# A change to a kernel

A Trainium2 kernel in Tile. Each change is traced through the code before it is run; then its result is given, and at the end why.

## The reference

~~~python
import jax, jax.numpy as jnp
from jax import lax
import numpy as np
D_MODEL = 2048
BATCH = 1
SEQ = 512
DEPTH = 1
D_A = D_MODEL // 2
HEAD_SIZE = 64
N_HEADS_A = D_A // HEAD_SIZE
LORA_W = 64
LORA_A = 64
D_B = D_MODEL // 2
CONV_GROUPS = 16
CONV_WIDTH = 3
N_BRANCH = 2
RMS_EPS = 1e-6
GN_EPS = 64e-5
COLS_A = 3 * D_A + LORA_W + LORA_A
OFF_ZA = COLS_A
OFF_B = OFF_ZA + D_A
OFF_GATE = OFF_B + 4 * D_B
N_IN = OFF_GATE + N_BRANCH * D_MODEL
kernel_name = "hybrid_rwkv7_shortconv_gated_merge"
def rms_norm(x, g):
    xf = x.astype(jnp.float32)
    y = xf * lax.rsqrt(jnp.mean(xf * xf, axis=-1, keepdims=True) + RMS_EPS)
    return (y * g.astype(jnp.float32)).astype(x.dtype)
def shift_time(u, n):
    return jnp.pad(u, ((0, 0), (n, 0), (0, 0)))[:, : u.shape[1]]
def wkv7_scan(r, decay, k, v, kk, b):
    def step(S, inp):
        r_t, w_t, k_t, v_t, kk_t, b_t = inp
        sa = jnp.einsum('bhvk,bhk->bhv', S, -kk_t)
        S = (S * w_t[:, :, None, :]
             + sa[..., None] * b_t[:, :, None, :]
             + v_t[..., None] * k_t[:, :, None, :])
        y_t = jnp.einsum('bhvk,bhk->bhv', S, r_t)
        return S, y_t
    xs = (jnp.swapaxes(r, 0, 1), jnp.swapaxes(decay, 0, 1), jnp.swapaxes(k, 0, 1),
          jnp.swapaxes(v, 0, 1), jnp.swapaxes(kk, 0, 1), jnp.swapaxes(b, 0, 1))
    bsz, _, nh, n = r.shape
    S0 = jnp.zeros((bsz, nh, n, n), jnp.float32)
    _, y = lax.scan(step, S0, xs)
    return jnp.swapaxes(y, 0, 1)
def rwkv7_mix(pa, w0, w2, a0, a2, k_k, k_a, r_k, lnx_g, lnx_b):
    bsz, t, _ = pa.shape
    pa = pa.astype(jnp.float32)
    r = pa[..., :D_A]
    k = pa[..., D_A:2 * D_A]
    v = pa[..., 2 * D_A:3 * D_A]
    xw = pa[..., 3 * D_A:3 * D_A + LORA_W]
    xa = pa[..., 3 * D_A + LORA_W:]
    f = lambda p: p.astype(jnp.float32)
    w_log = -jax.nn.softplus(-(f(w0) + jnp.tanh(xw) @ f(w2))) - 0.5
    decay = jnp.exp(-jnp.exp(w_log))
    a = jax.nn.sigmoid(f(a0) + xa @ f(a2))
    hs = (bsz, t, N_HEADS_A, HEAD_SIZE)
    kk = (k * f(k_k)).reshape(hs)
    kk = kk / jnp.maximum(jnp.sqrt(jnp.sum(kk * kk, axis=-1, keepdims=True)), 1e-12)
    k = k * (1.0 + (a - 1.0) * f(k_a))
    r_h, k_h, v_h = r.reshape(hs), k.reshape(hs), v.reshape(hs)
    b_h = kk * a.reshape(hs)
    y = wkv7_scan(r_h, decay.reshape(hs), k_h, v_h, kk, b_h)
    mu = jnp.mean(y, axis=-1, keepdims=True)
    var = jnp.mean(jnp.square(y - mu), axis=-1, keepdims=True)
    y = ((y - mu) * lax.rsqrt(var + GN_EPS)).reshape(bsz, t, D_A) * f(lnx_g) + f(lnx_b)
    bonus = jnp.sum(r_h * k_h * f(r_k), axis=-1, keepdims=True) * v_h
    return y + bonus.reshape(bsz, t, D_A)
def short_conv_mix(pb, conv_w):
    bg = pb[..., :D_B]
    cg = pb[..., D_B:2 * D_B]
    hb = pb[..., 2 * D_B:]
    u = cg * hb
    y = conv_w[0] * shift_time(u, 2) + conv_w[1] * shift_time(u, 1) + conv_w[2] * u
    return bg * y
def setup_inputs(seed: int = 0) -> dict:
    key = jax.random.key(seed)
    ks = jax.random.split(key, 24)
    L, D = DEPTH, D_MODEL
    nrm = lambda k, s, sc: jax.random.normal(k, s, jnp.float32) * sc
    return {
        "x": nrm(ks[0], (BATCH, SEQ, D), 1.0),
        "c": nrm(ks[1], (BATCH, D), 1.0),
        "ada_w": nrm(ks[2], (L, D, 3 * D), 0.5 * D ** -0.5),
        "ada_b": nrm(ks[3], (L, 3 * D), 0.01),
        "pre_gain": 1.0 + nrm(ks[4], (L, D), 0.05),
        "post_gain": 1.0 + nrm(ks[5], (L, D), 0.05),
        "w_in": nrm(ks[6], (L, D, N_IN), D ** -0.5),
        "mu_shift": jax.random.uniform(ks[7], (L, COLS_A), jnp.float32),
        "w0": nrm(ks[8], (L, D_A), 1.0),
        "w2": nrm(ks[9], (L, LORA_W, D_A), 0.5 * LORA_W ** -0.5),
        "a0": nrm(ks[10], (L, D_A), 0.5),
        "a2": nrm(ks[11], (L, LORA_A, D_A), 0.5 * LORA_A ** -0.5),
        "k_k": 0.85 + nrm(ks[12], (L, D_A), 0.05),
        "k_a": 1.0 + nrm(ks[13], (L, D_A), 0.05),
        "r_k": nrm(ks[14], (L, N_HEADS_A, HEAD_SIZE), 0.1),
        "lnx_gain": 1.0 + nrm(ks[15], (L, D_A), 0.05),
        "lnx_bias": nrm(ks[16], (L, D_A), 0.01),
        "conv_w": nrm(ks[17], (L, CONV_WIDTH, D_B), CONV_WIDTH ** -0.5),
        "p_a": nrm(ks[18], (L, D_A, D), D_A ** -0.5),
        "p_b": nrm(ks[19], (L, D_B, D), D_B ** -0.5),
        "w_out": nrm(ks[20], (L, D, D), D ** -0.5),
    }
def reference(x, c, ada_w, ada_b, pre_gain, post_gain, w_in, mu_shift, w0, w2, a0, a2,
              k_k, k_a, r_k, lnx_gain, lnx_bias, conv_w, p_a, p_b, w_out):
    D = D_MODEL
    c_act = jax.nn.silu(c)
    for l in range(DEPTH):
        mod = c_act @ ada_w[l] + ada_b[l]
        shift = mod[:, None, :D]
        scale = mod[:, None, D:2 * D]
        gate = mod[:, None, 2 * D:]
        h = rms_norm(x, pre_gain[l]) * (1.0 + scale) + shift
        proj = h @ w_in[l]
        pa = proj[..., :COLS_A]
        pa = pa + (shift_time(pa, 1) - pa) * mu_shift[l]
        z_a = proj[..., OFF_ZA:OFF_B]
        pb = proj[..., OFF_B:OFF_B + 3 * D_B]
        z_b = proj[..., OFF_B + 3 * D_B:OFF_GATE]
        g_a = proj[..., OFF_GATE:OFF_GATE + D]
        g_b = proj[..., OFF_GATE + D:]
        y_a = rwkv7_mix(pa, w0[l], w2[l], a0[l], a2[l], k_k[l], k_a[l], r_k[l],
                        lnx_gain[l], lnx_bias[l]).astype(x.dtype)
        y_a = (y_a * jax.nn.silu(z_a)) @ p_a[l]
        y_b = (short_conv_mix(pb, conv_w[l]) * jax.nn.silu(z_b)) @ p_b[l]
        m = jax.nn.sigmoid(g_a) * y_a + jax.nn.sigmoid(g_b) * y_b
        o = m @ w_out[l]
        x = x + gate * rms_norm(o, post_gain[l])
    return x
_drawn_inputs = setup_inputs
def setup_inputs(seed=0):
    import zlib
    import numpy as np
    out = dict(_drawn_inputs(seed))
    spreads = {}
    factors = {'ada_b': 4.421,
     'post_gain': 3.69,
     'w2': 3.985,
     'k_k': 36.959,
     'k_a': 4.656,
     'lnx_gain': 6.495,
     'lnx_bias': 51.062}
    for name, (base, spread) in spreads.items():
        noise = np.random.default_rng([zlib.crc32(name.encode()), seed]).standard_normal(out[name].shape)
        drawn = base * np.exp(spread * noise) if base else spread * noise
        out[name] = __import__('jax').numpy.asarray(drawn.astype(out[name].dtype))
    for name, factor in factors.items():
        out[name] = (out[name] * factor).astype(out[name].dtype)
    return out
~~~

## The kernel

This version passes the check below. Parts that the changes do not touch are left out, as marked.

~~~python
import math
from contextlib import ExitStack
import concourse.bass as bass
import concourse.tile as tile
from concourse import mybir
from concourse._compat import with_exitstack
F32 = mybir.dt.float32
F32R = mybir.dt.float32r
I32 = mybir.dt.int32
AF = mybir.ActivationFunctionType
ALU = mybir.AluOpType
PSUM = bass.MemoryType.PSUM
DRAM = bass.MemoryType.DRAM
P = 128
T = 512
D = 2048
KT = D // P
DA = 1024
NP = DA // P
NH = 2
HS = 64
C = 64
NC = T // C
HB = C // 2
RMS_EPS = 1e-6
GN_EPS = 64e-5
NQ = D // T
NG4 = 4
DECAY = math.exp(-0.5)
MAGIC = 0x5F3759DF
HOP, SURE, SOON, SUM = 0.2, 0.8, 0.5, 0.35
PACE = 106.0
T_R, T_K, T_V, T_LORA, T_ZA, T_BG, T_CG, T_HB, T_ZB, T_GA, T_GB = 0, 8, 16, 24, 25, 33, 41, 49, 57, 65, 81
NT_IN = 97
PRM = {}
# ... lines 36 to 40 left out
NPRM = _n
NY = 3
NYC = 10
NM = 42
NGB, NGA = 16, 14
BANKS = dict(mm=2, pg=2, pc=2, py=1, sm=1)
NR = 4
NTMP = 7
RAW = 4
GROUPS = ((0, 1, 0, 4), (0, 2, 4, 16), (1, 1, 0, 4), (2, 2, 0, 16), (4, 2, 0, 12), (6, 2, 0, 12), (4, 4, 12, 16),
          (8, 4, 0, 12), (12, 4, 0, 12))
NX = 3
NFULL = 2
KREST = 8
NXY = 0
FIRST = (T_R, T_K, T_V, T_LORA) + tuple(t + i for i in range(NX) for t in (T_CG, T_HB, T_BG, T_ZB))
NADA = 6
NOPEN = 3
NSEQ = 2
COST = dict(c=2.36, m=1.1, h=1.0, hi=0.68, lo=1.35, dve=0.72, pool=1.35, rate=380e3, lag=2.2, begin=25.0, late=3.6,
            ahead=0.7)
ALL = {getattr(mybir.EngineType, e) for e in ("PE", "DVE", "Activation", "Pool", "SP")}
@with_exitstack
def trunk(ctx: ExitStack, tc: tile.TileContext, xT_d, x_d, prm_d, crow_d, ada1_d, ada2_d, rows_d, w_d, lora_d, pa_d, pb_d,
          wo_d, out_d):
    nc = tc.nc
    V, A, G, TE, S = nc.vector, nc.scalar, nc.gpsimd, nc.tensor, nc.sync
    cst = ctx.enter_context(tc.tile_pool(name="cst", bufs=1))
    hp = ctx.enter_context(tc.tile_pool(name="hp", bufs=1))
    wp = ctx.enter_context(tc.tile_pool(name="wp", bufs=1))
    ev = ctx.enter_context(tc.tile_pool(name="ev", bufs=1))
    yp = ctx.enter_context(tc.tile_pool(name="yp", bufs=NY))
    dp = ctx.enter_context(tc.tile_pool(name="dp", bufs=2, space=DRAM))
    psp = {"mm": ctx.enter_context(tc.tile_pool(name="psp", bufs=1, space=PSUM))}
    psp["pg"] = psp["mm"]
    def bank(tag, name, n=T):
        return psp[tag].tile([P, T], F32, tag=tag, bufs=BANKS[tag], name=name)[:, 0:n]
    def yslot(name, dt=F32, pool=yp):
        return pool.tile([P, T], dt, tag="ys", name=name)
    prm = cst.tile([P, NPRM], F32, name="prm")
    A.dma_start(prm, prm_d)
    def pc(name, i, n=1):
        o = PRM[name] + i
        return prm[:, o:o + n]
    ident = cst.tile([P, P], F32, name="ident")
    G.memset(ident, 1.0)
    G.affine_select(ident, ident, [[-1, P]], ALU.is_equal, 0.0, base=0, channel_multiplier=1)
    ones = cst.tile([P, C], F32, name="ones")
    G.memset(ones, 1.0)
    hsum = ev.tile([P, T], F32, tag="cv", bufs=1, name="hsum")[:, 0:P]
# ... lines 91 to 93 left out
    hsumr = cst.tile([P, P], F32R, name="hsumr")
    V.tensor_copy(hsumr, hsum)
    gmask = cst.tile([P, P], F32, name="gmask")
# ... lines 97 to 101 left out
    omu = cst.tile([P, 25], F32, name="omu")
    V.tensor_scalar(omu, pc("mu", 0, 25), -1.0, 1.0, ALU.mult, ALU.add)
    hw0 = cst.tile([P, 16], F32, name="hw0")
    V.tensor_scalar(hw0, pc("w0", 0, 16), 0.5, None, ALU.mult)
    oka = cst.tile([P, 8], F32, name="oka")
    V.tensor_scalar(oka, pc("ka", 0, 8), -1.0, 1.0, ALU.mult, ALU.add)
    def hslot(name, dt=F32R):
        return hp.tile([P, T], dt, tag="h", bufs=2 * KT, name=name)
    hH, hL = [None] * KT, [None] * KT
    def rsqrt(y, s, u, it=3):
        V.tensor_scalar(y.bitcast(I32), s.bitcast(I32), 1, None, ALU.logical_shift_right)
        V.tensor_scalar(y.bitcast(I32), y.bitcast(I32), -1, MAGIC, ALU.mult, ALU.add)
        for _ in range(it):
            V.tensor_tensor(u, y, y, ALU.mult)
            V.scalar_tensor_tensor(u, u, -0.5, s, ALU.mult, ALU.mult)
            V.scalar_tensor_tensor(y, u, 1.5, y, ALU.add, ALU.mult)
    def split(H, L, src, eng=G):
        A.activation(H, src, AF.Copy)
        eng.tensor_tensor(L, src, H.bitcast(F32), ALU.subtract)
    def quarter(src, name):
        raw = wp.tile([P, 4, P], F32, tag="raw", bufs=RAW, name=f"raw_{name}")
        S.dma_start(raw, src)
        H = wp.tile([P, 4, P], F32R, tag="wH", bufs=4, name=f"wH_{name}")
        L = wp.tile([P, 4, P], F32R, tag="wL", bufs=4, name=f"wL_{name}")
        split(H, L, raw)
        return H, L
    def three(ps, wH, wL, xH, xL, start, stop):
        TE.matmul(ps, wH, xH, start=start, stop=False)
        TE.matmul(ps, wH, xL, start=False, stop=False)
        TE.matmul(ps, wL, xH, start=False, stop=stop)
    def product(ps, src, rH, rL, name):
        n = len(rH)
        for q in range(n // 4):
            H, L = quarter(src(q), f"{name}_{q}")
            for i in range(4):
                k = 4 * q + i
                three(ps, H[:, i, :], L[:, i, :], rH[k], rL[k], k == 0, k == n - 1)
    cs = cst.tile([P, KT], F32, name="cs")
# ... lines 140 to 142 left out
    first = {}
    mixers = ExitStack()
    gp = mixers.enter_context(tc.tile_pool(name="gp", bufs=4))
    for i in range(1 + NX):
        g4 = gp.tile([P, 4, T], F32, tag="Gm", name=f"firsts{i}")
        first.update({t: g4[:, k, :] for k, t in enumerate(FIRST[4 * i:4 * i + 4])})
    yb_s = dp.tile([NP, P, T], F32, tag="yb", bufs=1, name="yb_s")
    with tc.tile_pool(name="ap", bufs=1) as ap, tc.tile_pool(name="psa", bufs=1, space=PSUM) as psa:
# ... lines 151 to 153 left out
        crow = ap.tile([P, D], F32, tag="ada", bufs=NADA, name="crow")[0:1, :]
        A.dma_start(crow, crow_d)
        ada, accs = {}, {}
        def fetch(j, parts=(0, 1)):
            for i in parts:
                ada[j, i] = ap.tile([P, D], F32, tag="ada", bufs=NADA, name=f"ada{j}_{i}")
                S.dma_start(ada[j, i], ada1_d[j, i])
# ... lines 161 to 167 left out
        def load():
            k0, n, ts = blocks[len(raws)]
            raw = wp.tile([P, 4, P], F32, tag="raw", bufs=RAW, name=f"fraw{k0}_{ts[0]}")
            ts = sorted(ts)
            step = ts[1] - ts[0] if n < 4 else 1
            S.dma_start(raw.rearrange("p (i k) c -> p i k c", k=n),
                        w_d[ts[0]:ts[-1] + 1:step, k0 // 4, :, k0 % 4:k0 % 4 + n, :].rearrange("i p k c -> p i k c"))
            raws.append((raw, {t: n * i for i, t in enumerate(ts)}))
        def halve():
            k0, n, ts = blocks[len(loaded)]
            raw, at = raws[len(loaded)]
            H = wp.tile([P, 4, P], F32R, tag="wH", bufs=4, name=f"fH{k0}_{ts[0]}")
            L = wp.tile([P, 4, P], F32R, tag="wL", bufs=4, name=f"fL{k0}_{ts[0]}")
            split(H, L, raw)
            loaded.append((H, L, at))
# ... lines 183 to 185 left out
        orow = ap.tile([P, P], F32, name="orow")[0:1, :]
        G.memset(orow, 1.0)
        ab1 = ap.tile([P, KT], F32, name="ab1")
        V.tensor_scalar(ab1, pc("ab", KT, KT), 1.0, None, ALU.add)
        V.tensor_tensor(ab1, ab1, pc("pre", 0, KT), ALU.mult)
        cth = ap.tile([P, D], F32, tag="ada", bufs=NADA, name="cth")[0:1, :]
        A.activation(cth, crow, AF.Tanh, scale=0.5)
        V.scalar_tensor_tensor(crow, cth, 1.0, crow, ALU.add, ALU.mult)
        csr = psa.tile([P, D], F32, name="csr")
        def columns(j, i):
            if i == 0:
                accs[j] = ap.tile([P, 2], F32, tag="acc", bufs=3, name=f"acc{j}")
            V.scalar_tensor_tensor(ada[j, i], ada[j, i], 0.5, csr, ALU.mult, ALU.mult, accum_out=accs[j][:, i:i + 1])
        xs, md = {}, {}
        def scales(j):
            md[j] = ap.tile([P, 2], F32, tag="md", bufs=3, name=f"md{j}")
            A.activation(md[j][:, 1:2], accs[j][:, 1:2], AF.Identity, bias=ab1[:, j:j + 1], scale=pc("pre", j))
            A.activation(md[j][:, 0:1], accs[j][:, 0:1], AF.Identity, bias=pc("ab", j))
        def modulate(j, rstd):
            xs[j] = ap.tile([P, T], F32, tag="t", bufs=3, name=f"xs{j}")
            V.scalar_tensor_tensor(xs[j], xT[j], md[j][:, 1:2], rstd, ALU.mult, ALU.mult)
            hH[j], hL[j] = hslot(f"hH{j}"), hslot(f"hL{j}")
            A.activation(hH[j], xs[j], AF.Identity, bias=md[j][:, 0:1])
        def lower(j):
            V.scalar_tensor_tensor(hL[j], xs.pop(j), md[j][:, 0:1], hH[j].bitcast(F32), ALU.add, ALU.subtract)
        pss = bank("mm", "pss")
        for k in range(KT):
            sq = ap.tile([P, T], F32, tag="t", bufs=3, name=f"sq{k}")
# ... lines 214 to 219 left out
        sums = ap.tile([P, T], F32, tag="t", bufs=3, name="sums")
# ... lines 221 to 225 left out
        ms = ap.tile([P, 3, 4], F32, name="ms")
        V.tensor_scalar(ms[:, 0], pst, 1.0 / (32 * D), RMS_EPS, ALU.mult, ALU.add)
        rsqrt(ms[:, 1], ms[:, 0], ms[:, 2])
        rsb = ap.tile([P, 4, P], F32, tag="t", bufs=3, name="rsb")
# ... lines 230 to 238 left out
        rstd = ap.tile([P, T], F32, name="rstd")
# ... lines 240 to 247 left out
        now = COST["begin"]
# ... lines 249 to 255 left out
        done, opened, units, at = 0, [], [], {}
        for b, (k0, n, ts) in enumerate(blocks):
            units += [(b, t, k0, n) for t in ts]
        left = {b: len(ts) for b, (_, _, ts) in enumerate(blocks)}
        def land(size):
            clk["dma"] = max(clk["dma"], now + COST["lag"]) + size / COST["rate"]
            return clk["dma"]
        def begins(e):
            w, j = e
            return max(clk["dve"], lands[j] if w[0] == "c" else at[e])
# ... lines 266 to 297 left out
        def evict(t, k0, ps):
# ... lines 299 to 306 left out
            else:
                c = ap.tile([P, T], F32, tag="s", bufs=3, name=f"fs{k0}_{t}")
# ... lines 309 to 313 left out
        while units or opened:
# ... lines 315 to 332 left out
            if u[5] == n:
                opened.remove(u)
                evict(t, k0, ps)
                left[b] -= 1
                while done < len(blocks) and left[done] == 0:
                    done += 1
        order.__exit__(None, None, None)
    psp["pc"] = psp["py"] = psp["sm"] = ctx.enter_context(tc.tile_pool(name="psq", bufs=1, space=PSUM))
    early = [("b", j, T_GB + j) for j in range(NGB)] + [("a", j, T_GA + j) for j in range(KT - NGA, KT)]
    gate_s = {e[:2]: k for k, e in enumerate(early)}
    th_s = dp.tile([len(early), P, T], F32, tag="th", bufs=1, name="th_s")
    ya_s = dp.tile([NP, P, T], F32, tag="ya", bufs=1, name="ya_s")
    za = {}
    with tc.tile_pool(name="rp", bufs=1) as rp, tc.manual_schedule(engines=ALL):
        now = 0.0
        busy = dict(DVE=0.0, ACT=0.0, POOL=0.0, DMA=0.0, port=0.0)
        sides = []
        def spend(t):
            nonlocal now
            now += t
        def run(eng, cost, f, *args, **kw):
            two = eng in ("POOL", "DVE2")
            e = eng[:3] if eng == "DVE2" else eng
            while busy[e] > now + SOON:
                yield busy[e] - SOON
            f(*args, **kw)
            busy[e] = max(now, busy[e], busy["port"] if two else 0.0) + cost
            if two:
                busy["port"] = busy[e]
            return busy[e] + HOP
        def fetch(size, out, src, fixed=1.9):
            S.dma_start(out, src)
            begin = max(now, busy["DMA"])
            busy["DMA"] = begin + size / 300.0
            return busy["DMA"] + fixed
        books = {tag: [[0.0] for _ in range(n)] for tag, n in BANKS.items()}
        def take(tag, name, n=T):
            while books[tag][0][0] is None or books[tag][0][0] > now:
                yield now + 0.25 if books[tag][0][0] is None else books[tag][0][0]
            books[tag].pop(0)
            book = [None]
            books[tag].append(book)
            return bank(tag, name, n), book
        def four(ps):
            return ps.rearrange("p (a b) -> p a b", a=4)
        def tmp(name, dt=F32):
            return rp.tile([P, T], dt, tag="t", bufs=NTMP, name=name)
        def c3(t):
            return t.rearrange("p (c t) -> p c t", c=NC)
        def two_products(ps, w, H, L):
            TE.matmul(ps, w, H, start=True, stop=False)
            TE.matmul(ps, w, L, start=False, stop=True)
            spend(0.46)
        def slow_rsqrt(eng, cost, y, v, u):
            yield from run("DVE", cost, V.tensor_scalar, y.bitcast(I32), v.bitcast(I32), 1, None, ALU.logical_shift_right)
            yield from run("DVE", cost, V.tensor_scalar, y.bitcast(I32), y.bitcast(I32), -1, MAGIC, ALU.mult, ALU.add)
            for _ in range(3):
                yield from run(eng, cost, V.tensor_tensor, u, y, y, ALU.mult)
                yield from run(eng, cost, V.scalar_tensor_tensor, u, u, -0.5, v, ALU.mult, ALU.mult)
                t = yield from run(eng, cost, V.scalar_tensor_tensor, y, u, 1.5, y, ALU.add, ALU.mult)
            return t
        halves = (slice(0, HS), slice(HS, P))
        hold, rkv, ops = {}, [dict() for _ in range(NP)], [dict() for _ in range(NP)]
        def lerp(dst, ps, i):
            m = ev.tile([P, T], F32, tag="th", bufs=1, name=f"lm{i}")
            t = yield from run("ACT", 0.68, A.activation, m, ps, AF.Copy, scale=pc("mu", i))
            yield t
            yield from run("DVE", 0.72, V.scalar_tensor_tensor, dst[:, 1:T], ps[:, 1:T], omu[:, i:i + 1], m[:, 0:T - 1],
                           ALU.mult, ALU.add)
            t = yield from run("DVE", 0.2, V.tensor_scalar, dst[:, 0:1], ps[:, 0:1], omu[:, i:i + 1], None, ALU.mult)
            return t
        def use_rkv(j, t, ps, book):
            if t // NP == 2:
                pad = rp.tile([P, T + 2 * C], F32, tag="v", bufs=2, name=f"v{t}")
                d = pad[:, C:C + T]
                yield from run("POOL", 0.16, G.memset, pad[:, 0:C], 0.0)
                yield from run("POOL", 0.16, G.memset, pad[:, C + T:], 0.0)
                rkv[j]["vpad"] = pad
            else:
                d = rp.tile([P, T], F32, tag="rk", bufs=2, name=f"rk{t}")
            book[0] = yield from lerp(d, ps, t)
            yield book[0]
            rkv[j]["rkv"[t // NP]] = d
        def evac_z(ps, book, name):
            th = ev.tile([P, T], F32, tag="th", bufs=1, name=f"th_{name}")
            yield (yield from run("ACT", 0.62, A.activation, th, ps, AF.Tanh, scale=0.5))
            o = yslot(name)
            book[0] = yield from run("DVE", 0.69, V.scalar_tensor_tensor, o, th, 1.0, ps, ALU.add, ALU.mult)
            return o
        def use_cg(i, ps, book):
            cg = ev.tile([P, T], F32, tag="cv", bufs=1, name=f"cg{i}")
            book[0] = yield from run("ACT", 0.62, A.activation, cg, ps, AF.Copy)
            hold["cg", i] = cg
        def use_hb(i, ps, book):
            u = ev.tile([P, T], F32, tag="u", bufs=1, name=f"u{i}")
            book[0] = yield from run("DVE", 0.69, V.tensor_tensor, u, ps, hold.pop(("cg", i)), ALU.mult)
            yield book[0]
            v = ev.tile([P, T], F32, tag="cv", bufs=1, name=f"cv{i}")
            yield (yield from run("ACT", 0.73, A.activation, v, u, AF.Copy, scale=pc("cw", 16 + i)))
            yield from run("DVE2", 0.72, V.scalar_tensor_tensor, v[:, 1:T], u[:, 0:T - 1], pc("cw", 8 + i), v[:, 1:T],
                           ALU.mult, ALU.add)
            yield from run("DVE2", 1.0, V.scalar_tensor_tensor, v[:, 2:T], u[:, 0:T - 2], pc("cw", i), v[:, 2:T],
                           ALU.mult, ALU.add)
            hold["cv", i] = v
        def use_bg(i, ps, book):
            book[0] = yield from run("DVE", 0.69, V.tensor_tensor, hold["cv", i], ps, hold["cv", i], ALU.mult)
        def use_zb(i, ps, book):
            yb = yield from evac_z(ps, book, f"yb{i}")
            t = yield from run("DVE2", 0.7, V.scalar_tensor_tensor, yb, hold.pop(("cv", i)), 0.5, yb, ALU.mult, ALU.mult)
            yield t
            fetch(256, yb_s[i], yb)
        def use_conv(i, t, f, ps, book):
            if i < NX:
                book[0] = yield from run("DVE", 0.69, V.tensor_tensor, first[t], ps, first[t], ALU.add)
                yield book[0]
                ps, book = first[t], [None]
            yield from f(i, ps, book)
            if i < NX and f is use_zb:
                at["extra"] += 1
        def use_za(j, ps, book):
            za[j] = yield from evac_z(ps, book, f"za{j}")
        def use_gate(k, ps, book):
            th = yslot(f"th{k}")
            book[0] = yield from run("ACT", 0.62, A.activation, th, ps, AF.Tanh, scale=0.5)
            yield book[0]
            fetch(256, th_s[k], th)
        USES = ((T_CG, use_cg), (T_HB, use_hb), (T_BG, use_bg), (T_ZB, use_zb))
        due = []
        def uses():
            while True:
                while not due:
                    yield now + 0.3
                due[0][0] = max(due[0][0], now)
                yield due[0][0]
                yield from due.pop(0)[1]
        keep = rp.tile([P, NC // 4, C], F32, name="keep")
        laH = [rp.tile([P, T], F32R, name=f"laH{i}") for i in range(2)]
        laL = rp.tile([P, T], F32R, name="laL")
        wz = rp.tile([P, 2, P], F32R, name="wz")
        BKs = [rp.tile([P, NC, 2, P], F32, name="BK0"), None]
        GG = rp.tile([P, 2, NC, P], F32, name="GG0")
        XB = rp.tile([P, NC, P], F32, name="XB")
        SB = rp.tile([P, 2, P], F32, name="SB")
        UB = rp.tile([P, P], F32, name="UB")
        rooms = {}
        def zeros():
            yield from run("POOL", 0.2, G.memset, keep, 1.0)
            yield from run("POOL", 0.2, G.memset, keep[:, :, 0:1], 0.0)
            for z, t in ((BKs[0], 1.9), (XB, 1.0), (SB, 0.3), (UB, 0.2)):
                yield from run("POOL", t, G.memset, z, 0.0)
            at["zeros"] = 1
        def room_of(name, zero=False):
            if name not in rooms:
                rooms[name] = gp.tile([P, 2, NC, P], F32, tag="Gm", name=name)
                if zero:
                    yield (yield from run("POOL", 1.0, G.memset, rooms[name][:, 0], 0.0))
            return rooms[name][:, 0], rooms[name][:, 1]
# ... lines 490 to 501 left out
                yield from run("POOL", 1.3, G.tensor_tensor, laL[b, :], la[b, :], laH[i][b, :].bitcast(F32), ALU.subtract)
# ... lines 503 to 508 left out
        def lowrank(ps, w, i):
            TE.matmul(ps, w, laH[i], start=True, stop=False)
            TE.matmul(ps, wz[:, i], laL, start=False, stop=True)
            spend(0.46)
        def prepare(j, got, out):
            n = f"_{j}"
            wa = rp.tile([P, 2, P], F32R, tag="wa", name="wa" + n)
# ... lines 516 to 523 left out
                t = yield from run("POOL", 0.46, G.tensor_tensor, wa[o, i], raw[o, 0, i], raw[o, 1, i], ALU.subtract)
# ... lines 525 to 533 left out
            yield from run("DVE", 0.55, V.tensor_scalar, lw, lw, -0.5 * DECAY, -0.5 * DECAY, ALU.mult, ALU.add)
# ... lines 535 to 540 left out
            dec = rp.tile([P, NC, C + 1], F32, tag="dec", name="dec" + n)
# ... lines 542 to 545 left out
            end = rp.tile([P, NC], F32, tag="end", bufs=3, name="end" + n)
            yield from run("ACT", 0.22, A.activation, end.unsqueeze(2), dec[:, :, C:C + 1], AF.Copy)
            yield from run("DVE", 0.55, V.tensor_scalar, a, a, 0.5, 0.5, ALU.mult, ALU.add)
# ... lines 549 to 555 left out
            yield SURE + (yield from run("POOL", 1.3, G.tensor_tensor, sL, sq, sH.bitcast(F32), ALU.subtract))
# ... lines 557 to 559 left out
            book[0] = yield from run("DVE", 0.69, V.tensor_scalar, sq, psk, 1e-24, None, ALU.max)
            kk = tmp("kk" + n)
            u = tmp("u" + n)
            yield from run("POOL", 0.82, G.tensor_scalar, u, a, pc("ka", j), oka[:, j:j + 1], ALU.mult, ALU.add)
# ... lines 564 to 569 left out
            if j == 1:
                BKs[1] = gp.tile([P, NC, 2, P], F32, tag="Gm", name="BK1")
                yield (yield from run("POOL", 1.9, G.memset, BKs[1], 0.0))
            AR = rp.tile([P, NC, P], F32, tag="AR", bufs=2, name="AR" + n)
            BK = BKs[j % 2]
# ... lines 575 to 588 left out
            yield SURE + (yield from run("POOL", 1.3, G.tensor_tensor, bL, kr, bH.bitcast(F32), ALU.subtract))
# ... lines 590 to 594 left out
            bon = rp.tile([P, T], F32, tag="bon", bufs=2, name="bon" + n)
            book[0] = yield from run("DVE", 0.69, V.tensor_tensor, bon, psb, vv, ALU.mult)
            out.update(bon=bon)
        def invert(j, AR, out, made, **_):
            n = f"_{j}"
            yield made + SURE
            GB, GK = (yield from room_of("GG")) if j % 2 else (GG[:, 0], GG[:, 1])
            BK = BKs[j % 2]
# ... lines 603 to 609 left out
                    book[0] = yield from run("DVE", 0.7, V.tensor_tensor, g[:, c0:c0 + 4, :], four(pg),
                                             gmask.unsqueeze(1).to_broadcast([P, 4, P]), ALU.mult)
# ... lines 612 to 616 left out
            NB = NH * NC * 2
            s1 = dp.tile([NH * NC, 2, HB, HB], F32, tag="s1", name="s1" + n)
# ... lines 619 to 622 left out
            M = rp.tile([P, NC * P], F32, tag="M", name="M" + n)
            wide = lambda r: M[r:r + NB].rearrange("p (a b) -> p a b", a=HB)
            part = lambda i, h: M[blk[h][1], i * NC * HB:(i + 1) * NC * HB].rearrange("p (c t) -> p c t", c=NC)
            X, XT = wide(0), wide(C)
            TT = M.rearrange("p (a b) -> p a b", a=HB)
            Xg = rp.tile([P, HB, HB // NG4], F32, tag="Xg", name="Xg" + n)
# ... lines 629 to 636 left out
            for s in range(HB - 1):
                m, u = HB - 1 - s, s // NG4 + 1
                w = rp.tile([P, 76], F32, tag="invt", name=f"invt{n}_{s}")[:, 0:m * u].rearrange(
# ... lines 640 to 648 left out
            s2 = dp.tile([NH * NC, 2, HB, HB], F32, tag="s2", name="s2" + n)
            s3 = dp.tile([NH * NC, 2, HB, HB], F32, tag="s3", name="s3" + n)
# ... lines 651 to 687 left out
        def chunks(j, AR, GB, GK, bon, end, vpad, solved, **_):
# ... lines 689 to 693 left out
            BK = BKs[j % 2]
# ... lines 695 to 766 left out
            st = rp.tile([P, 4, NC], F32, tag="st", name="st" + n)
# ... lines 768 to 770 left out
            yield from run("DVE", 0.69, V.tensor_reduce, m, yt, mybir.AxisListType.X, ALU.add)
            yield from run("DVE", 0.17, V.tensor_scalar, m, m, 1.0 / HS, None, ALU.mult)
            yield (yield from run("DVE2", 0.7, V.tensor_tensor, yt, yt, m.unsqueeze(2).to_broadcast([P, NC, C]), ALU.subtract))
            yield (yield from run("ACT", 0.63, A.activation, y2, yt, AF.Square))
            yield from run("DVE", 0.69, V.tensor_reduce, s, y2, mybir.AxisListType.X, ALU.add)
            yield from run("DVE", 0.17, V.tensor_scalar, s, s, 1.0 / HS, GN_EPS, ALU.mult, ALU.add)
# ... lines 777 to 789 left out
            yield (yield from run("POOL", 1.3, G.tensor_tensor, y, y, bon, ALU.add))
# ... lines 791 to 804 left out
        def room(j):
            return at["ops"] >= j and (j < NR - 2 or j - (NR - 2) in turned)
        def order():
            while triples or convs or gates or waiting:
                if triples and at["extra"] == NX - NFULL and (triples[0][1] != T_K or room(triples[0][0])):
                    j, t = triples.pop(0)
                    begun.add(j)
                    yield t + j, 0, lambda *ps, j=j, t=t: use_rkv(j, t + j, *ps)
                elif gates and gates[0] <= at["chunks"] + (0 if convs else 1):
                    j = gates.pop(0)
                    yield T_ZA + j, 0, lambda *ps, j=j: use_za(j, *ps)
                elif convs:
                    t, f, i = convs.pop(0)
                    yield t, KREST if i < NX else 0, lambda *ps, i=i, t=t, f=f: use_conv(i, t, f, *ps)
                elif waiting:
                    b, j, t = waiting.pop(0)
                    yield t, 0, lambda *ps, k=gate_s[b, j]: use_gate(k, *ps)
                else:
                    yield None
        def loader():
            for tile in order():
                if tile is None:
                    yield now + 0.5
                    continue
                t, k0, use = tile
                rec = []
                tiles.append((t, k0, use, rec))
                for q in range(k0 // 4, KT // 4):
                    while raw_book[0][0] is None or raw_book[0][0] > now:
                        yield now + 0.25 if raw_book[0][0] is None else raw_book[0][0]
                    raw_book.pop(0)
                    book = [None]
                    raw_book.append(book)
                    raw = wp.tile([P, 4, P], F32, tag="raw", bufs=RAW, name=f"raw_c{t}_{q}")
                    land = fetch(256, raw, w_d[t, q])
                    raws.append((raw, land, book, rec, f"c{t}_{q}"))
                while len(tiles) > 1:
                    yield now + 0.5
            tiles.append(None)
        def high():
            while True:
                while not raws:
                    yield now + 0.25
                raw, land, book, rec, name = raws.pop(0)
                yield land
                while part_book[0][0] is None or part_book[0][0] > now:
                    yield now + 0.25 if part_book[0][0] is None else part_book[0][0]
                part_book.pop(0)
                done = [None]
                part_book.append(done)
                H = wp.tile([P, 4, P], F32R, tag="wH", bufs=4, name=f"wH_{name}")
                t = yield from run("ACT", 0.63, A.activation, H, raw, AF.Copy)
                parts.append((t, H, raw, book, rec, done, name))
        def low():
            while True:
                while not parts:
                    yield now + 0.25
                t, H, raw, book, rec, done, name = parts.pop(0)
                yield t
                L = wp.tile([P, 4, P], F32R, tag="wL", bufs=4, name=f"wL_{name}")
                book[0] = yield from run("POOL", 1.3, G.tensor_tensor, L, raw, H.bitcast(F32), ALU.subtract)
                rec.append((H, L, book[0], done))
        def dense():
            while True:
                while not tiles:
                    yield False
                if tiles[0] is None:
                    return
                t, k0, use, rec = tiles[0]
                while books["mm"][0][0] is None or books["mm"][0][0] > now:
                    yield False
                ps, book = next_of(take("mm", f"ps_c{t}"))
                for q in range(k0 // 4, KT // 4):
                    while len(rec) <= q - k0 // 4 or rec[q - k0 // 4][2] > now:
                        yield False
                    H, L, _, done = rec[q - k0 // 4]
                    for i in range(4):
                        k = 4 * q + i
                        three(ps, H[:, i, :], L[:, i, :], hH[k], hL[k], k == k0, k == KT - 1)
                        spend(0.681)
                        if i == 3:
                            done[0] = now
                        yield True
                tiles.pop(0)
                due.append([now + SUM, use(ps, book)])
        def next_of(g):
            try:
                next(g)
            except StopIteration as e:
                return e.value
            raise AssertionError
        def side(name, behind, make):
            for j in range(NP):
                while not behind(j):
                    yield now + 0.3
                yield from make(j)
                at[name] = j + 1
        def paced(j):
            return j in begun and now >= (j - 1) * PACE and at["low"]
        due.append([0.0, use_rkv(0, T_K, first[T_K], [None])])
        due.append([0.0, lowrank_operands()])
        for t in (T_V, T_R):
            due.append([0.0, use_rkv(0, t, first[t], [None])])
        for i in range(NFULL):
            for t, f in USES:
                due.append([0.0, f(i, first[t + i], [None])])
        sides = [[g, 0.0] for g in (
            high(), low(), loader(), uses(),
            side("chunks", lambda j: "solved" in ops[j] and "bon" in ops[j], lambda j: chunks(j, **ops[j])),
            side("ops", paced, lambda j: prepare(j, rkv[j], ops[j])),
            side("inv", lambda j: at["made"] > j, lambda j: invert(j, out=ops[j], **ops[j])),
            zeros())]
        stream, idle = dense(), 0.0
        while stream or any(sd[0] for sd in sides[4:]) or due:
            for sd in sides:
                while sd[0] and sd[1] <= now:
                    try:
                        sd[1] = next(sd[0])
                    except StopIteration:
                        sd[0] = None
            if stream:
                try:
                    if not next(stream):
                        spend(0.1)
                        idle += 0.1
                except StopIteration:
                    stream = None
            else:
                spend(0.1)
    mixers.close()
    with tc.tile_pool(name="mp", bufs=1) as mp, tc.tile_pool(name="yc", bufs=NYC) as yc:
        def mslot(name, dt=F32):
            return mp.tile([P, T], dt, tag="ms", bufs=NM, name=name)
        def tanh_gate(j, tg, name, slot):
            ps1 = bank("mm", f"pg_{name}{j}")
            product(ps1, lambda q: w_d[tg + j, q], hH, hL, f"g{name}{j}")
            th = slot(f"th_{name}{j}")
            A.activation(th, ps1, AF.Tanh, scale=0.5)
            return th
        def gated(j, tg, p_d, yH, yL, name):
            if (name, j) in held:
                th = held.pop((name, j))
            elif (name, j) in gate_s:
                th = ev.tile([P, T], F32, tag=("th", "cv")[j % 2], bufs=1, name=f"th_{name}{j}")
                S.dma_start(th, th_s[gate_s[name, j]])
            else:
                th = tanh_gate(j, tg, name, lambda nm: ev.tile([P, T], F32, tag="th", bufs=1, name=nm))
            ps2 = bank("pg", f"py_{name}{j}")
            product(ps2, lambda q: p_d[j, q], yH, yL, f"p{name}{j}")
            return th, ps2
# ... lines 955 to 962 left out
        onesr = mp.tile([P, P], F32R, name="onesr")
# ... lines 964 to 966 left out
        def gate_load(e):
            rows[e] = mslot(f"gr{e}")
            S.dma_start(rows[e], ada2_d[e % KT, :, e // KT * T:(e // KT + 1) * T])
        def gate_add(e):
            n, kk = e // KT, e % KT
            if kk:
                V.scalar_tensor_tensor(gsum[n], rows.pop(e), cs[:, kk:kk + 1], gsum[n], ALU.mult, ALU.add)
            else:
                gsum[n] = mslot("gsum") if n == NQ - 1 else bank(("pc", "pc", "mm")[n], f"gsum{n}")
                V.tensor_scalar(gsum[n], rows.pop(e), cs[:, 0:1], None, ALU.mult)
        def gate_split(n):
            gates[n] = mslot(f"gH{n}", F32R), mslot(f"gL{n}", F32R)
            row = gsum.pop(n)
            V.tensor_copy(gates[n][0], row)
            V.tensor_tensor(gates[n][1], row, gates[n][0].bitcast(F32), ALU.subtract)
        def gate_row(n):
            rr = [yslot(f"row{n}_{i}", pool=yc) for i in range(2)]
            for i in range(2):
                S.dma_start(rr[i], rows_d[i:i + 1, n * T:(n + 1) * T].to_broadcast([P, T]))
            pg = bank("pg" if n == 2 else "sm", f"pgate{n}")
            gH, gL = gates.pop(n)
            TE.matmul(pg, onesr, gH, start=True, stop=False)
            TE.matmul(pg, onesr, gL, start=False, stop=True)
            gg[n] = mslot(f"gg{n}")
            V.tensor_tensor(gg[n], pg, rr[0], ALU.add)
            V.tensor_tensor(gg[n], gg[n], rr[1], ALU.mult)
        def at_place(i):
            return (2 * i, 2 * i + 1) if i < KT else (KT + i,)
        def gate_step(i):
            if i - 2 in ENDS:
                gate_row(ENDS.index(i - 2))
            if i >= 2:
                for e in at_place(i - 2):
                    if e < NQ * KT:
                        gate_add(e)
            for e in at_place(i):
                if e < NQ * KT:
                    gate_load(e)
            if i in ENDS:
                gate_split(ENDS.index(i))
        ENDS = [max(i for i in range(3 * KT) if (n + 1) * KT - 1 in at_place(i)) + 3 for n in range(NQ)]
# ... lines 1008 to 1016 left out
        for i in range(NP):
            if i < NP - 1:
                ya = ev.tile([P, T], F32, tag=("cv", "u")[i % 2], bufs=1, name=f"ya{i}")
# ... lines 1020 to 1022 left out
            H = yslot(f"aH{i}", F32R, yc)
            L = yslot(f"aL{i}", F32R) if i < NY - 1 else mslot(f"aL{i}", F32R)
# ... lines 1025 to 1027 left out
        mH, mL, mm = [None] * KT, [None] * KT, {}
        def low(j):
            V.scalar_tensor_tensor(mL[j], mm.pop(j), 0.5, mH[j].bitcast(F32), ALU.mult, ALU.subtract)
        for i, j in enumerate((1, 0) + tuple(range(2, KT))):
# ... lines 1032 to 1035 left out
            mm[j] = ev.tile([P, T], F32, tag="u", bufs=1, name=f"mm{j}")
# ... lines 1037 to 1043 left out
        ssq = cst.tile([P, 4, NQ], F32, name="ssq")
        def wo(n, k, last):
            raw = mslot(f"wo{n}_{k}") if last else wp.tile([P, T], F32, tag="raw", bufs=RAW, name=f"wo{n}_{k}")
            S.dma_start(raw, wo_d[k, :, n * T:(n + 1) * T])
            if last:
                H, L = hslot(f"oH{k}"), hslot(f"oL{k}")
            else:
                H = wp.tile([P, T], F32R, tag="wH", bufs=4, name=f"oH{n}_{k}")
                L = wp.tile([P, T], F32R, tag="wL", bufs=4, name=f"oL{n}_{k}")
            split(H, L, raw, V if last else G)
            return H, L
        def osum(i, n, ps):
            sq = ev.tile([P, T], F32, tag="th", bufs=1, name=f"osq{i}_{n}")
            A.activation(sq, ps, AF.Square, accum_out=ssq[:, i, n:n + 1])
        def omm(ps, i, k, W):
            m0 = slice(i * P, (i + 1) * P)
            three(ps, mH[k][:, m0], mL[k][:, m0], W[0], W[1], k == 0, k == KT - 1)
        for n in range(NQ - 1):
            tags = ("pc", "pc", "py", "sm") if n % 2 == 0 else ("mm", "mm", "pg", "pg")
            pso = [bank(tags[i], f"po{n}_{i}") for i in range(4)]
            for k in range(KT):
                W = wo(n, k, False)
# ... lines 1066 to 1074 left out
        for i in range(4):
            rs = cst.tile([P, 4], F32, tag="rs", bufs=2, name=f"ors{i}")
# ... lines 1077 to 1085 left out
            og = ev.tile([P, T], F32, tag=("u", "cv")[i % 2], bufs=1, name=f"ol{i}")
# ... lines 1087 to 1096 left out
_INS = ["xT", "x", "prm", "crow", "ada1", "ada2", "rows", "w", "lora", "pa", "pb", "wo"]
def _lay(x, c, ada_w, ada_b, pre_gain, post_gain, w_in, mu_shift, w0, w2, a0, a2, k_k, k_a, r_k, lnx_gain, lnx_bias,
         conv_w, p_a, p_b, w_out):
    import numpy as np
    def cols(v):
        return np.asarray(v).reshape(-1, P).T
    def quarters(w):
        w = np.asarray(w)
        k, n = w.shape
        return w.reshape(k // T, 4, P, n // P, P).transpose(3, 0, 2, 1, 4)
    ada = np.asarray(ada_w)[0]
    ab = np.asarray(ada_b)[0]
    return {
# ... lines 1110 to 1118 left out
        "lora": np.stack([np.tile(np.asarray(v)[0], (2, 1)).reshape(P, NP, P) for v in (w2, a2)], axis=2).transpose(
# ... lines 1120 to 1124 left out
def kernel(**inputs):
# ... lines 1126 to 1133 left out
    for name in _INS:
        a = _np.ascontiguousarray(laid[name])
        arrays[f"in_{name}_dram"] = a
        args.append(nc.dram_tensor(f"in_{name}_dram", a.shape, _mybir.dt.from_np(a.dtype), kind="ExternalInput").ap())
    args.append(nc.dram_tensor("out_0_dram", (T, D), _mybir.dt.float32, kind="ExternalOutput").ap())
# ... lines 1139 to 1143 left out
~~~

## The check

Each version is built for the chip and then run in the instruction-level simulator with its race detector on. The run must end, and the outputs must be finite and agree with the reference within bounds. A version can fail by a data race, a semaphore race, a deadlock, NaN or inf, wrong values, a read of memory that it has not written, or a refusal by the build. The simulator fills memory that was never written with NaN and refuses most reads of bytes that still belong to an earlier tile. Tile gives a tile its slot at its first write; tiles of one tag take their slots in the order in which the code first writes them, while other ready work may be reordered; a deadlock over slots is found when the kernel is built.

## Change 1, to the kernel above

~~~diff
--- before.py
+++ after.py
@@ -28,7 +28,7 @@
 NG4 = 4
 DECAY = math.exp(-0.5)
 MAGIC = 0x5F3759DF
-HOP, SURE, SOON, SUM = 0.2, 0.8, 0.5, 0.35
+HOP, SURE, SOON, SUM = 0.2, 0.6, 1.2, 0.35
 PACE = 106.0
 T_R, T_K, T_V, T_LORA, T_ZA, T_BG, T_CG, T_HB, T_ZB, T_GA, T_GB = 0, 8, 16, 24, 25, 33, 41, 49, 57, 65, 81
 NT_IN = 97
@@ -345,7 +345,7 @@
     za = {}
     with tc.tile_pool(name="rp", bufs=1) as rp, tc.manual_schedule(engines=ALL):
         now = 0.0
-        busy = dict(DVE=0.0, ACT=0.0, POOL=0.0, DMA=0.0, port=0.0)
+        busy, port = dict(DVE=0.0, ACT=0.0, POOL=0.0, DMA=0.0), []
         sides = []
         def spend(t):
             nonlocal now
@@ -356,9 +356,16 @@
             while busy[e] > now + SOON:
                 yield busy[e] - SOON
             f(*args, **kw)
-            busy[e] = max(now, busy[e], busy["port"] if two else 0.0) + cost
+            t = max(now, busy[e])
             if two:
-                busy["port"] = busy[e]
+                while port and port[0][1] <= now:
+                    port.pop(0)
+                for b, c in port:
+                    if b < t + cost and t < c:
+                        t = c
+                port.append((t, t + cost))
+                port.sort()
+            busy[e] = t + cost
             return busy[e] + HOP
         def fetch(size, out, src, fixed=1.9):
             S.dma_start(out, src)
@@ -414,10 +421,9 @@
             yield book[0]
             rkv[j]["rkv"[t // NP]] = d
         def evac_z(ps, book, name):
-            th = ev.tile([P, T], F32, tag="th", bufs=1, name=f"th_{name}")
-            yield (yield from run("ACT", 0.62, A.activation, th, ps, AF.Tanh, scale=0.5))
             o = yslot(name)
-            book[0] = yield from run("DVE", 0.69, V.scalar_tensor_tensor, o, th, 1.0, ps, ALU.add, ALU.mult)
+            yield (yield from run("ACT", 0.62, A.activation, o, ps, AF.Tanh, scale=0.5))
+            book[0] = yield from run("DVE", 0.69, V.scalar_tensor_tensor, o, o, 1.0, ps, ALU.add, ALU.mult)
             return o
         def use_cg(i, ps, book):
             cg = ev.tile([P, T], F32, tag="cv", bufs=1, name=f"cg{i}")
@@ -441,13 +447,10 @@
             t = yield from run("DVE2", 0.7, V.scalar_tensor_tensor, yb, hold.pop(("cv", i)), 0.5, yb, ALU.mult, ALU.mult)
             yield t
             fetch(256, yb_s[i], yb)
-        def use_conv(i, t, f, ps, book):
-            if i < NX:
-                book[0] = yield from run("DVE", 0.69, V.tensor_tensor, first[t], ps, first[t], ALU.add)
-                yield book[0]
-                ps, book = first[t], [None]
-            yield from f(i, ps, book)
-            if i < NX and f is use_zb:
+        def rest_of(i, t, f, ps, book):
+            book[0] = yield from run("DVE", 0.69, V.tensor_tensor, first[t], ps, first[t], ALU.add)
+            due.append([book[0], f(i, first[t], [None])])
+            if f is use_zb:
                 at["extra"] += 1
         def use_za(j, ps, book):
             za[j] = yield from evac_z(ps, book, f"za{j}")
@@ -457,14 +460,14 @@
             yield book[0]
             fetch(256, th_s[k], th)
         USES = ((T_CG, use_cg), (T_HB, use_hb), (T_BG, use_bg), (T_ZB, use_zb))
-        due = []
-        def uses():
+        soon, due = [], []
+        def uses(what):
             while True:
-                while not due:
+                while not what:
                     yield now + 0.3
-                due[0][0] = max(due[0][0], now)
-                yield due[0][0]
-                yield from due.pop(0)[1]
+                yield what[0][0]
+                yield from what[0][1]
+                what.pop(0)
         keep = rp.tile([P, NC // 4, C], F32, name="keep")
         laH = [rp.tile([P, T], F32R, name=f"laH{i}") for i in range(2)]
         laL = rp.tile([P, T], F32R, name="laL")
@@ -815,7 +818,10 @@
                     yield T_ZA + j, 0, lambda *ps, j=j: use_za(j, *ps)
                 elif convs:
                     t, f, i = convs.pop(0)
-                    yield t, KREST if i < NX else 0, lambda *ps, i=i, t=t, f=f: use_conv(i, t, f, *ps)
+                    if i < NX:
+                        yield t, KREST, lambda *ps, i=i, t=t, f=f: rest_of(i, t, f, *ps)
+                    else:
+                        yield t, 0, lambda *ps, i=i, f=f: f(i, *ps)
                 elif waiting:
                     b, j, t = waiting.pop(0)
                     yield t, 0, lambda *ps, k=gate_s[b, j]: use_gate(k, *ps)
@@ -836,7 +842,7 @@
                     book = [None]
                     raw_book.append(book)
                     raw = wp.tile([P, 4, P], F32, tag="raw", bufs=RAW, name=f"raw_c{t}_{q}")
-                    land = fetch(256, raw, w_d[t, q])
+                    land = fetch(256, raw, w_d[t, q]) if now else fetch(0, raw, w_d[t, q], 0.0)
                     raws.append((raw, land, book, rec, f"c{t}_{q}"))
                 while len(tiles) > 1:
                     yield now + 0.5
@@ -880,13 +886,16 @@
                     H, L, _, done = rec[q - k0 // 4]
                     for i in range(4):
                         k = 4 * q + i
-                        three(ps, H[:, i, :], L[:, i, :], hH[k], hL[k], k == k0, k == KT - 1)
-                        spend(0.681)
-                        if i == 3:
-                            done[0] = now
-                        yield True
+                        for w, x in ((H, hH), (H, hL), (L, hH)):
+                            TE.matmul(ps, w[:, i, :], x[k], start=(k == k0 and x is hH and w is H),
+                                      stop=(k == KT - 1 and w is L))
+                            spend(0.227)
+                            if i == 3 and w is L:
+                                done[0] = now
+                            yield True
                 tiles.pop(0)
-                due.append([now + SUM, use(ps, book)])
+                what = due if t < T_LORA or T_BG <= t < T_GA and not k0 else soon
+                what.append([now + SUM, use(ps, book)])
         def next_of(g):
             try:
                 next(g)
@@ -909,13 +918,13 @@
             for t, f in USES:
                 due.append([0.0, f(i, first[t + i], [None])])
         sides = [[g, 0.0] for g in (
-            high(), low(), loader(), uses(),
+            high(), low(), loader(), uses(soon), uses(due),
             side("chunks", lambda j: "solved" in ops[j] and "bon" in ops[j], lambda j: chunks(j, **ops[j])),
             side("ops", paced, lambda j: prepare(j, rkv[j], ops[j])),
             side("inv", lambda j: at["made"] > j, lambda j: invert(j, out=ops[j], **ops[j])),
             zeros())]
         stream, idle = dense(), 0.0
-        while stream or any(sd[0] for sd in sides[4:]) or due:
+        while stream or any(sd[0] for sd in sides[5:]) or due or soon:
             for sd in sides:
                 while sd[0] and sd[1] <= now:
                     try:
~~~

### Trace

1. Hunks in order.
- `SURE` 0.8→0.6, `SOON` 0.5→1.2: constants of the host-side clock that sets issue order under `manual_schedule`.
- `busy`/`port`, `run`: port booking becomes an interval list; no tile touched.
- `evac_z`: the `th` tile is dropped; Tanh writes the `ys` slot `o`, and VectorE updates `o` in place from `ps`.
- `use_conv` → `rest_of`: adds `ps` into `first[t]`, appends `f(i, first[t], [None])` to `due`, counts `at["extra"]` at once.
- `uses(what)`: two consumers, `soon` and `due`; pop after the item ends.
- `order`: `rest_of` for `i < NX`, plain `f(i, *ps)` otherwise.
- `loader`: landing time 0 while `now` is 0.
- `dense`: three matmuls with a yield after each; routing of the use to `due` or `soon`. Touches `mm` banks, tags `cv`, `u`, `ys`, `rk`, `v`, and `hold`.
- `sides` gains an entry; the slice becomes `[5:]`.

2. Clock hunks. Tile generates the semaphores from the traced accesses, so these constants move issue order, not synchronisation. In `run`, the loop over the sorted `port` pushes `t` past each overlapping interval and `busy[e] = t + cost` stays finite. In `loader`, both branches issue `S.dma_start(out, src)`; only the time booked in `busy["DMA"]` and the returned time differ.

3. `evac_z`. ScalarE writes `o = tanh(0.5·ps)`; `V.scalar_tensor_tensor(o, o, 1.0, ps, add, mult)` gives `(o+1)·ps`, the value produced before. Input and output overlap fully. At most one tensor input is in PSUM, the limit the Trainium skill's "PSUM — Partial Sum Buffer" sets for VectorE; with `ps = first[t]` both inputs are SBUF from partition 0. The `ys` slot (3 buffers) is claimed one instruction earlier, at the Tanh. The tag `th` loses a user, which removes a wait on `lm` in `lerp`.

4. Matmul flags. The order is (H,hH), (H,hL), (L,hH), as in `three`. `start` holds only at `k == k0` on the first; `stop` at `k == 15` on the third. With `k0 = KREST = 8`, `q` runs 2..3 and `k` 8..15, so `start` falls on k=8. Other sides can now issue matmuls between the three. These go to `pg`, `pc`, `py`, `sm` tiles, separate live tiles and so separate banks; their `start` clears no bit in the `mm` bank. `done[0] = now` is set after the last reader of `L` in the quarter.

5. Routing. `t < T_LORA or T_BG <= t < T_GA and not k0` parses as `t < 24 or (33 <= t < 65 and not k0)`.
- r, k, v tiles (t = j, 8+j, 16+j): `due`.
- `T_ZA + j` = 25..32: `soon`.
- Conv tiles: BG 33..40, CG 41..48, HB 49..56, ZB 57..64. With `k0 = 0` (i ≥ 3): `due`. With `k0 = 8` (i < 3): `rest_of` on `soon`.
- Gates 65..96: `soon`.
Every user of `cv`, `u`, `hold`, `rk`, `v` and `th` among the printed uses therefore runs on `due`, one item at a time. `soon` touches `ys`, `first[t]`, `za` and `th_s`.

6. Does `hold` stay in order? `convs` is built in lines left out; `USES` gives the order CG, HB, BG, ZB. At start `due` holds 12 items, the last 8 being i = 0, 1. For i = 2, `rest_of` runs for t = 43, 51, 35, 59 in `soon` order, and each appends behind whatever `due` holds. `use_cg(2)` sets `hold["cg",2]` before `use_hb(2)` pops it, and `hold["cv",2]` precedes `use_bg(2)` and `use_zb(2)`.

7. Can `use_cg(3)` enter `due` before `use_zb(2)`? That would claim the single `cv` slot while `cv2` awaits its last reader. Tile 59 finishes at time `n` and is appended to `soon` for `n + 0.35`. Tile 44, or an r/k/v tile, needs 48 × 0.227 = 10.9 units of matmul before it reaches `due`. `rest_of` waits in `run` only while `busy["DVE"] > now + 1.2`; each side issues only within 1.2 of the engine's backlog, so the backlog stays at a few units. Items ahead in `soon` hold one or two instructions each. `use_zb(2)` is queued first, which leaves the `cv` chain cg2, cv2, cg3 intact.

8. `first[t]` read after the add. The add is traced before `due.append`, and `f` reads `first[t]` later in program order; Tile tracks that read-after-write, across ScalarE and on VectorE alike. `book[0]` frees the `mm` bank at the add, its only reader.

9. Earlier `at["extra"]`. It reaches `NX - NFULL = 1` at `rest_of` of tile 59, before `use_zb(2)` has run, and opens the triples. `begun.add(j)` then lets `prepare(1)` start once `now >= 0`. The hazard is `BKs[1] = gp.tile(tag="Gm")`: the 4 `Gm` slots hold firsts0..3. `BK1` takes the slot first freed; firsts0 (r, k, v, lora) is read by the first four `due` items. `prepare(1)` needs `rkv[1]`, written by `use_rkv(1, …)`, which sits on `due` behind `use_zb(2)`: the loader picks the next tile only when one remains, and that tile ends 10.9 later. All four firsts are thus read out before pair 1's operands exist. How `prepare` waits for `got` is left out.

10. `ys` pressure. `za[j]` holds a slot until `chunks(j)`; `gates[0] <= at["chunks"] + (0 if convs else 1)` allows one held `za` while convs remain and two afterwards. With convs: `za` 1, `yb` 1, one free. After convs: `za` 2, `th{k}` 1. New overlap: the last `yb` on `due` with `za{j+1}` or `th0` on `soon`. The fourth writer waits for a release. `yb` is released by its VectorE multiply and `fetch(256, yb_s[i], yb)`. Could the Tanh of a fourth tile block ScalarE ahead of something `yb` needs? After its own Tanh, `yb` needs only VectorE and the sync queue, neither waiting on the later Tanh. If `th0` is written first, its release needs only its store, and `yb` follows. The store is issued at `book[0]`, within a unit of the Tanh; raw loads queued ahead of it depend on `raw_book` slots already read by issued instructions. Whether `chunks` also takes `ys` slots is in lines left out.

11. Loop exit. `sides[5:]` is chunks, ops, inv, zeros, as `[4:]` was. Popping after completion keeps `due` and `soon` non-empty until the last `fetch` is issued, so `th_s[29]` and `yb_s[7]` are written before `gated` reads them. `what[0]` stays the same item during its run, since others only append. Space does not grow: no tag or buffer count changes.

12. Weighing. Values, flags and operands are unchanged in effect. No fault is certain. The possible one is a slot deadlock at build under the new issue order, on `ys` or `Gm`, through parts left out. The riskiest new access is the read of `first[t]` moved onto `due`, closed by `due.append([book[0], f(i, first[t], [None])])` following the add and by the routing line that keeps all `cv` users on one queue. The forecast is a pass.

Verdict before the run: it passes the check (chance of passing: 72 in 100).

### Result

The version passed the check. It also gave the right result on a Trainium2 chip.

## Why change 1 passed

A near version produced NaN or inf:

~~~text
NonfiniteError: th_s_1753 has 65536 nan elements, 100%
~~~

From that version to this one:

~~~diff
--- before.py
+++ after.py
@@ -467,5 +467,6 @@
                     yield now + 0.3
                 yield what[0][0]
-                yield from what.pop(0)[1]
+                yield from what[0][1]
+                what.pop(0)
         keep = rp.tile([P, NC // 4, C], F32, name="keep")
         laH = [rp.tile([P, T], F32R, name=f"laH{i}") for i in range(2)]
~~~

The rule comes from the code: an instruction exists only if its generator is stepped before `while stream or any(sd[0] for sd in sides[5:]) or due or soon` ends. The two `uses` sides are not in `sides[5:]`, so only a non-empty list keeps the loop alive for them.

`use_gate` issues the Tanh, does `yield book[0]`, and only then `fetch(256, th_s[k], th)`. With `yield from what[0][1]` followed by `what.pop(0)`, `soon` stays non-empty until that store is traced.

The near version has `yield from what.pop(0)[1]`, which empties `soon` as the last item starts. With `dense` and the other sides finished, the loop ends at a yield inside `use_gate` and the store is never traced. `gated` then runs `S.dma_start(th, th_s[gate_s[name, j]])` on unwritten DRAM. The message counts 65536 NaN at 100%, which is 128 × 512, one slice of the 16 + 14 = 30 in `th_s`. It is likely the last gate tile; the message names no index. A chip run of that version: not run.

The kernel before the change also popped first, in `yield from due.pop(0)[1]`. No printed line guarded it there; likely a side in `sides[4:]`, such as `chunks`, was still alive under the old clock and kept the loop turning.

The trace in hindsight. Step 11 decided it: popping after completion keeps the lists non-empty until the last `fetch`. Step 12 ranked the `first[t]` read as riskiest; the near run points to the loop exit instead.

Step 11, "`th_s[29]` and `yb_s[7]` are written before `gated` reads them": `gated` reads only `th_s`; the reader of `yb_s` is not printed. Step 9, "start once `now >= 0`": `paced` also requires `at["low"]`.

Steps 6, 9 and 10 rested on left-out lines (`convs`, `prepare`, `chunks`). The passing build settles their doubt about slot deadlock on `ys` and `Gm` for this issue order.

To carry over. When a change retimes or splits the queues of a host-side generator scheduler, check the exit condition against the last item: every instruction after its final `yield`, such as a store to DRAM, must be traced before the loop can end. An item removed from its queue before it finishes is invisible to that condition.
